# Four-layer forward pass: gated delta rule, windowed attention, mixed block, PEER

A Trainium2 kernel in Tile, and a series of changes to it. Each change is traced through the code, then its result is given.

The kernel keeps the residual stream transposed in the SBUF tile hT, as 8 blocks of 128 channels by 256 tokens, and sends it through gdn, ffn, swa, mix and peer. Each projection loads weights by DMA, splits weights and activations into high and low F32R parts, and sums three TensorE products per block in PSUM; VectorE and ScalarE then scale, normalise and evacuate the sums. The strings GDN, SWA, MIX and PEER list the steps of a phase, and play calls them in that order so that independent work can interleave. PSUM is split into the pools pp (2 slots), pm (2) and pa (4), with acc4 taking all of pa for a long accumulation. Tile generates every semaphore from the recorded reads and writes, and a tag's slot passes on only when all accessors of its earlier tile are done.

## The inputs

The reference program's inputs, by name, type and shape:

~~~text
x: float32 [1, 256, 1024]
a_norm_w: float32 [1, 1024]
a_w_in: float32 [1, 1024, 6176]
a_conv_w: float32 [1, 4, 4096]
a_a_log: float32 [1, 16]
a_dt_bias: float32 [1, 16]
a_out_norm_w: float32 [1, 128]
a_w_out: float32 [1, 2048, 1024]
kv_norm_w: float32 [1024]
w_kv: float32 [1024, 512]
b_norm_w: float32 [1, 1024]
b_w_q: float32 [1, 1024, 1024]
b_sinks: float32 [1, 16]
b_w_o: float32 [1, 1024, 1024]
rel_bias_table: float32 [32, 16]
ffn_norm_w: float32 [2, 1024]
ffn_w_up: float32 [2, 1024, 5632]
ffn_conv_w: float32 [2, 3, 5632]
ffn_conv_b: float32 [2, 5632]
ffn_w_down: float32 [2, 2816, 1024]
final_norm_w: float32 [1024]
norm1_g_2: float32 [1, 1024]
w_in_2: float32 [1, 1024, 5632]
conv_dw_w_2: float32 [1, 31, 1024]
conv_dw_b_2: float32 [1, 1024]
conv_ln_g_2: float32 [1, 1024]
conv_ln_b_2: float32 [1, 1024]
conv_w_pw_2: float32 [1, 1024, 1024]
attn_sink_2: float32 [1, 16]
attn_w_o_2: float32 [1, 1024, 1024]
w_out_2: float32 [1, 1024, 1024]
norm2_g_2: float32 [1, 1024]
peer_w_query_2: float32 [1, 1024, 2048]
peer_sub_keys_2: float32 [1, 2, 128, 128]
peer_u_2: float32 [1, 16384, 1024]
peer_v_2: float32 [1, 16384, 1024]
final_g_2: float32 [1024]
~~~

## The kernel

This version passes the check below. Parts that the changes do not touch are left out, as marked.

~~~python
import math
from contextlib import ExitStack
import numpy as np
import concourse.bass as bass
import concourse.tile as tile
from concourse import mybir
from concourse._compat import with_exitstack
F32 = mybir.dt.float32
F32R = mybir.dt.float32r
U32 = mybir.dt.uint32
BF16 = mybir.dt.bfloat16
F16 = mybir.dt.float16
AF = mybir.ActivationFunctionType
ALU = mybir.AluOpType
AX = mybir.AxisListType
PSUM = bass.MemoryType.PSUM
DRAM = bass.MemoryType.DRAM
P = 128
T = 256
D = 1024
DB = D // P
EPS = 1e-6
NEG = -1e30
C_U, C_NEG = 0, 128
C_MX = 256
C_N = 320
def shape_constants():
    c = np.zeros((P, C_N), np.float32)
    p = np.arange(P)[:, None]
    f = np.arange(P)[None, :]
    c0 = np.concatenate([p == f, f + 0 * p], axis=1).astype(np.float32)
    c[:, C_U : C_U + P] = p <= f
    c[:, C_NEG : C_NEG + P] = np.where(p <= f, 0.0, NEG)
    r, g = p % 64, np.arange(64)[None, :]
    c[:, C_MX : C_MX + 64] = (r >= 32) & (g < 32)
    qi = np.arange(P)[:, None, None]
    qb = np.arange(2)[None, :, None]
    ki = np.arange(T)[None, None, :]
    dist = np.abs(qb * P + qi - ki)
    dd = np.where(dist <= 128, dist, 1e33).astype(np.float32).reshape(P, 2 * T)
# ... lines 41 to 44 left out
    large = 16 + (np.log(np.maximum(n, 1) / 16.0) / math.log(128 / 16) * 16).astype(np.int32)
    bucket = np.where(n < 16, n, np.minimum(large, 31))
    oh = np.zeros((33, 383), np.float32)
    oh[bucket, m] = ok
    oh[32] = np.where(ok, 0.0, NEG)
    return {"c_head": c0, "c_main": c, "c_dist": dd, "c_rel": oh}
GDN = "d0 d1 d2 z0 p0 d3 p1 p2 p3 v1 b0 z2 v0 i0 s1 z1 s0 z3 o1 v2 v3 i2 o0 s2 s3 o2 o3"
SWA = "q2 q0 S0 S1 P0 q1 S3 S2 P1 S4 P3 o0 P2 P4 q3 S5 o1 S7 P7 S6 P5 P6 o2 o3"
MIX = ("q0 c0 d0 q3 c1 d1 g4 k0 q2 S1 S0 q1 P0 c2 d2 S2 P1 S3 P2 g0 S4 g6 P3 P4 g5 S5 S6 P5 S7 P6 o0 P7 c3 d3 g7 o1 g1 "
       "o2 L0 o3 s12 s8 a0")
PEER = " ".join([f"q{i} k{i}" for i in range(8)] + [f"T{i}" for i in range(8)] + [f"u{i}" for i in range(32)])
NW = [0, 0, 2, 1]
AHEAD = 4
KQ, XP = 3, 2
class Net:
    def __init__(self, ctx, tc, I, out, upto=1023, dbg=None):
        self.ctx, self.tc, self.nc, self.I, self.out = ctx, tc, tc.nc, I, out
        self.upto, self.dbg = upto, dbg
        e = ctx.enter_context
        self.c0 = e(tc.tile_pool(name="c0", bufs=1))
        self.xp = e(tc.tile_pool(name="xp", bufs=1))
        self.sp = e(tc.tile_pool(name="sp", bufs=2))
        self.dp = e(tc.tile_pool(name="dp", bufs=1, space=DRAM))
        self.pp = e(tc.tile_pool(name="pp", bufs=2, space=PSUM))
        self.pm = e(tc.tile_pool(name="pm", bufs=2, space=PSUM))
        self.pa = e(tc.tile_pool(name="pa", bufs=4, space=PSUM))
        self.uid = self.nwide = 0
        self.credit = AHEAD
        self.wide = False
        self.x = None
    def nm(self, s):
        self.uid += 1
        return f"{s}_{self.uid}"
    def t(self, pool, shape, tag, dt=F32, **kw):
        return pool.tile(shape, dt, tag=tag, name=self.nm(tag), **kw)
    def ps(self, which="pm"):
        if which == "pp" and self.credit:
            which = ("pp", "pp", "pa", "pa", "pa", "pa")[self.nwide % 6]
            self.nwide += 1
            self.credit -= 1
        elif which == "pp" and self.wide:
            self.nwide += 1
            which = ("pp", "pa", "pa")[self.nwide % 3]
        pool = {"pp": self.pp, "pm": self.pm, "pa": self.pa}[which]
        return self.t(pool, [P, 512], which)
    def setup(self):
        nc, I, cp = self.nc, self.I, self.cp
        head = self.t(self.c0, [P, 2 * P], "c_head")
        nc.sync.dma_start(head, I["c_head"])
        self.ident, self.iota = head[:, 0:P], head[:, P:]
        self.hT = self.t(cp, [P, DB, T], "hT")
        self.c = self.t(cp, [P, C_N], "c_main")
        self.ones = self.t(self.c0, [P, 1], "ones")
        nc.vector.memset(self.ones, 1.0)
        warm = self.t(self.sp, [P, 1], "warm")
        nc.scalar.copy(warm, self.ones)
        def vec(a):
            return a.rearrange("a (r c) -> (a r) c", c=P)
        with self.tc.tile_pool(name="setup", bufs=1) as st:
            xt = self.t(st, [P, 2, D], "xt")
            nrow = self.t(st, [P, P], "rows", bufs=4)
            nc.sync.dma_start(nrow[0:DB, :], vec(I["a_norm_w"]))
            for b in range(2):
                nc.sync.dma_start(xt[:, b, :], I["x"][0, b * P : (b + 1) * P, :])
            nc.scalar.dma_start(self.c, I["c_main"])
            self.ahead = {}
            if self.upto & 1:
                w = I["a_w_in"][0]
                self.ab = self.wsplit(w[:, 6144:6176].rearrange("(k p) c -> p k c", p=P), DB, 32)
                f = next(f for f in GDN.split() if f[0] in "pvz")
                c0 = dict(p=1024, v=2048, z=4096)[f[0]] + (256 if f[0] == "p" else 512) * int(f[1])
                self.ahead = {(c0, kh): self.colhalf(w, c0, kh) for kh in range(2)}
            def xtrans():
                for kb in range(0, DB, 2):
                    pt = self.ps()
                    for k2 in range(2):
                        for b in range(2):
                            nc.tensor.transpose(
                                pt[:, k2 * T + b * P : k2 * T + (b + 1) * P],
                                xt[:, b, (kb + k2) * P : (kb + k2 + 1) * P], self.ident)
                    nc.vector.tensor_copy(self.hT[:, kb : kb + 2, :], pt.rearrange("p (k t) -> p k t", k=2))
            def rows(parts, key, queues=(nc.scalar,)):
                n = sum(a.shape[0] for a in parts)
                rt = self.t(st, [P, P], "rows", bufs=4)
                at = 0
                for i, a in enumerate(parts):
                    o = rt[at : at + a.shape[0], :]
                    queues[i % len(queues)].dma_start(o.rearrange("k (a r) -> k a r", a=4) if len(a.shape) > 2 else o, a)
                    at += a.shape[0]
                return rowcols(rt, n, key)
            def rowcols(rt, n, key):
                pt = self.ps()
                nc.tensor.transpose(pt[:, :n], rt[:n, :], self.ident[:n, :n])
                ct = self.t(cp, [P, n], "cols" + key)
                nc.vector.tensor_copy(ct, pt[:, :n])
                return ct
# ... lines 141 to 166 left out
            lo, hi = rows([dw[0:128]], "dw0"), rows([dw[128:248]], "dw1")
            self.dw = [(lo if j < 16 else hi)[:, (j % 16) * 8 : (j % 16) * 8 + 8] for j in range(31)]
    def wsplit(self, src, a, b):
        nc = self.nc
        raw = self.t(self.wp, [P, a, b], "raw")
        nc.sync.dma_start(raw, src)
        wh = self.t(self.wp, [P, a, b], "wh", F32R)
        nc.scalar.copy(wh, raw)
        wl = self.t(self.wp, [P, a, b], "wl", F32R)
        nc.gpsimd.tensor_sub(wl, raw, wh.bitcast(F32))
        return wh, wl
    def mm3(self, out, wh, wl, xh, xl, start, stop, skip=False):
        mm = self.nc.tensor.matmul
        mm(out, wh, xh, start=start, stop=False, skip_group_check=skip)
        mm(out, wh, xl, start=False, stop=False, skip_group_check=skip)
        mm(out, wl, xh, start=False, stop=stop, skip_group_check=skip)
    def colhalf(self, w, c0, kh):
        src = w[kh * 512 : (kh + 1) * 512, c0 : c0 + 256]
        return self.wsplit(src.rearrange("(k p) c -> p k c", p=P), 4, 256)
    def proj(self, w, c0, x):
        ps = self.ps("pp")
        for kh in range(2):
            wh, wl = self.ahead.pop((c0, kh), None) or self.colhalf(w, c0, kh)
            for m in range(2):
                for k in range(4):
                    s, kk = slice(m * P, (m + 1) * P), kh * 4 + k
                    self.mm3(ps[:, m * T : (m + 1) * T], wh[:, k, s], wl[:, k, s], x[0][:, kk, :], x[1][:, kk, :],
                             kk == 0 and m == 0, kk == DB - 1, True)
        return ps.rearrange("p (m t) -> p m t", m=2)
    def acc4(self):
        self.wide = False
        return [self.ps("pa") for _ in range(4)]
    def kouter(self, acc, w, k, xh, xl, start, stop):
        wh, wl = self.wsplit(w[k * P : (k + 1) * P, :].unsqueeze(1), 1, D)
        for m in range(8):
            s = slice(m * P, (m + 1) * P)
            o = acc[m // 2][:, (m % 2) * T : (m % 2 + 1) * T]
            self.mm3(o, wh[:, 0, s], wl[:, 0, s], xh, xl, start and m % 2 == 0, stop, True)
    def residual(self, acc, w=None, pool=None):
        x = self.pair(pool) if w is not None else None
        for i in range(4):
            h = self.hT[:, 2 * i : 2 * i + 2, :]
            self.nc.vector.tensor_add(h, acc[i].rearrange("p (m t) -> p m t", m=2), h)
            if x:
                for k in (2 * i, 2 * i + 1):
                    self.split_block(x, self.hT[:, k, :], w, k)
        self.x = x
    def rowcast(self, out, col):
        self.nc.tensor.matmul(out, col.to_broadcast([P, P]), self.ident, start=True, stop=True)
    def tokstat(self, src, pool, tag, square=True, w=None):
        nc = self.nc
        q = self.t(pool, [P, 4, T], tag, bufs=2)
        if square:
            q2 = self.t(pool, [P, 4, T], tag, bufs=2)
            for i, o in enumerate((q, q2)):
                if w is None:
                    nc.scalar.activation(o, src[:, 4 * i : 4 * i + 4, :], AF.Square)
                else:
                    for k in range(4):
                        kk = 4 * i + k
                        nc.scalar.activation(o[:, k, :], src[:, kk, :], AF.Square, scale=w[:, kk : kk + 1])
            nc.vector.tensor_add(q, q, q2)
        else:
            nc.vector.tensor_add(q, src[:, 0:4, :], src[:, 4:8, :])
        nc.vector.tensor_add(q[:, 0:2, :], q[:, 0:2, :], q[:, 2:4, :])
        ps = self.ps()
        for b in range(2):
            for k in range(2):
                nc.tensor.matmul(ps[:, b : b + 1], q[:, k, b * P : (b + 1) * P], self.ones[:, 0:1],
                                 start=k == 0, stop=k == 1)
        return ps[:, 0:2]
    def rcol(self, ms, tag="rcol"):
        nc = self.nc
        col = self.t(self.sp, [P, 2], tag)
        nc.vector.tensor_scalar(col, ms, 1.0 / D, EPS, op0=ALU.mult, op1=ALU.add)
        nc.gpsimd.tensor_tensor(col, col, self.mhalf().to_broadcast([P, 2]), op=ALU.pow)
        return col
    def rrow(self, col, pool=None, tag="rrow"):
        pr = self.ps()
        for b in range(2):
            self.rowcast(pr[:, b * P : (b + 1) * P], col[:, b : b + 1])
        row = self.t(pool or self.sp, [P, T], tag)
        self.nc.vector.tensor_copy(row, pr[:, :T])
        return row
    def rstd(self, src, pool, tag):
        col = self.rcol(self.tokstat(src, pool, tag))
        return col, self.rrow(col)
    def mhalf(self):
        if not hasattr(self, "_mh"):
            self._mh = self.t(self.c0, [P, 2], "mhalf")
            self.nc.vector.memset(self._mh[:, 0:1], -0.5)
            self.nc.vector.memset(self._mh[:, 1:2], 0.5)
        return self._mh[:, 0:1]
    def phalf(self):
        self.mhalf()
        return self._mh[:, 1:2]
    def pair(self, pool=None):
        return [self.t(pool or self.xp, [P, DB, T], tag, F32R) for tag in ("xh", "xl")]
    def split_block(self, x, src, w, k):
        nc = self.nc
        nc.scalar.activation(x[0][:, k, :], src, AF.Copy, scale=w[:, k : k + 1])
        nc.vector.scalar_tensor_tensor(x[1][:, k, :], src, w[:, k : k + 1], x[0][:, k, :].bitcast(F32),
                                       op0=ALU.mult, op1=ALU.subtract)
    def split_scaled(self, src, w, pool=None):
        x = self.pair(pool)
        for k in range(DB):
            self.split_block(x, src[:, k, :], w, k)
        return x
    def input(self, w):
        x, self.x = self.x or self.split_scaled(self.hT, w), None
        return x
    def bc(self, row, m=2):
        return row.unsqueeze(1).to_broadcast([P, m, T])
    def gdn(self):
# ... lines 281 to 283 left out
        gp = self.ctx_gdn.enter_context(tc.tile_pool(name="gdn", bufs=1))
        g2 = self.ctx_gdn.enter_context(tc.tile_pool(name="gdn2", bufs=1))
        t = self.t
        rcol, rrow = self.rstd(self.hT, g2, "dt")
        def cc(a, n):
            return self.c[:, a : a + n]
# ... lines 290 to 342 left out
        st = dict(x=x, rrow=rrow, gp=gp, g2=g2, g=g, gc=gc, beta=beta, ekd=ekd, neg=neg, w_in=w_in, grp={},
                  scr=[t(self.dp, [P, 8, P], f"scrn{i}") for i in range(4)])
        def inverse(g0, st):
            self.wide = False
            for _ in zip(*[self.gdn_inverse(grp, st) for grp in (g0, g0 + 1)]):
                pass
        self.play(GDN, **{c: lambda i, f=f: f(i, st) for c, f in dict(
            d=self.gdn_decay, p=self.gdn_prep, b=self.gdn_blocks, z=self.gdn_z, v=self.gdn_v, i=inverse, s=self.gdn_scan,
            o=self.gdn_out).items()})
        acc = self.acc4()
        for k in range(0, 16, 2):
            src = st["grp"][k // 4]["o"].rearrange("p h b c -> p h (b c)")[:, k % 4 : k % 4 + 2, :]
            ohl = t(g2, [P, 2, 2, T], "dt", F32R, bufs=2)
            nc.scalar.copy(ohl[:, 0], src)
            nc.vector.tensor_sub(ohl[:, 1], src, ohl[:, 0].bitcast(F32))
            for kk in range(2):
                self.kouter(acc, I["a_w_out"][0], k + kk, ohl[:, 0, kk, :], ohl[:, 1, kk, :], k + kk == 0,
                            k + kk == 15)
        self.residual(acc, self.v["ffn_norm_w"][:, 0:8])
    def gdn_conv(self, grp, c0, st, dst):
        nc, g2 = self.nc, st["g2"]
        ps = self.proj(st["w_in"], c0, st["x"])
        xp = self.t(g2, [P, 2, 3 + T], "xpad", bufs=XP)
        nc.vector.memset(xp[:, :, 0:3], 0.0)
        nc.vector.tensor_mul(xp[:, :, 3:], ps, self.bc(st["rrow"]))
        for m in range(2):
            blk = c0 // P + m
            w = [self.aconv[:, j, blk : blk + 1] for j in range(4)]
            if c0 >= 2048:
                nc.scalar.mul(dst[:, m, :], xp[:, m, 0:T], w[0])
            else:
                nc.vector.tensor_scalar_mul(dst[:, m, :], xp[:, m, 0:T], w[0])
            for j in range(1, 4):
                nc.vector.scalar_tensor_tensor(dst[:, m, :], xp[:, m, j : j + T], w[j], dst[:, m, :],
                                               op0=ALU.mult, op1=ALU.add)
        nc.scalar.activation(dst, dst, AF.Silu)
    def gdn_decay(self, grp, st):
        nc, gp, c, t = self.nc, st["gp"], self.c, self.t
        at = t(gp, [P, 8, P], f"at{grp}")
        dt = at.rearrange("p (h b) c -> p h b c", b=2)
        qd = t(gp, [P, 4, P], f"qd{grp}")
        for h in range(0, 4, 2):
            ps = self.ps()
            blk = [(2 * h2 + b, 4 * grp + h + h2, dt[:, h + h2, b, :], b) for h2 in range(2) for b in range(2)]
            for i, hh, _, b in blk:
                nc.tensor.matmul(ps[:, i * P : (i + 1) * P], st["g"][:, b, hh : hh + 1].to_broadcast([P, P]),
                                 c[:, C_U : C_U + P], start=True, stop=True)
            nc.scalar.activation(qd[:, h : h + 2, :], ps.rearrange("p (h b c) -> p h b c", h=2, b=2)[:, :, 1, :],
                                 AF.Exp)
# ... lines 392 to 394 left out
        nc.scalar.activation(dt, dt, AF.Exp)
        st["grp"][grp] = dict(at=at, qd=qd)
    def gdn_prep(self, grp, st):
        nc, g2, gp, c = self.nc, st["g2"], st["gp"], self.c
        t = self.t
        hs = slice(4 * grp, 4 * grp + 4)
        at, qd = st["grp"][grp]["at"], st["grp"][grp]["qd"]
        dt = at.rearrange("p (h b) c -> p h b c", b=2)
        kq = t(g2, [P, 2, 2, T], "kq", bufs=KQ)
        self.gdn_conv(grp, 1024 + 256 * grp, st, kq[:, 0])
        self.gdn_conv(grp, 256 * grp, st, kq[:, 1])
        ps = self.ps()
        for w in range(2):
            sq = t(g2, [P, 2, T], "vn", bufs=2)
            nc.scalar.activation(sq, kq[:, w], AF.Square)
            for h in range(2):
                for b in range(2):
                    i = w * 4 + h * 2 + b
                    nc.tensor.matmul(ps[:, i : i + 1], sq[:, h, b * P : (b + 1) * P], self.ones[:, 0:1],
                                     start=True, stop=True)
        ss = t(gp, [P, 2, 2, 2], f"ss{grp}")
        ssf = ss.rearrange("p w h b -> p (w h b)")
# ... lines 417 to 449 left out
        for h in range(2):
            nc.tensor.transpose(ps[:, h * P : (h + 1) * P], kq[:, 0, h, 0:P], self.ident)
        for h in range(4):
            hh = 4 * grp + h
            nc.scalar.activation(kd[:, h, :], ps[:, (h // 2) * P : (h // 2 + 1) * P], AF.Copy,
                                 scale=st["ekd"][:, hh : hh + 1])
        k1 = t(gp, [P, 2, P], f"k1{grp}")
        nc.scalar.copy(k1, kq[:, 0, :, P:])
        for h in range(2):
            nc.gpsimd.tensor_tensor(qd[:, 2 * h : 2 * h + 2, :], kq[:, 1, h, P:].unsqueeze(1).to_broadcast([P, 2, P]),
                                    qd[:, 2 * h : 2 * h + 2, :], op=ALU.mult)
        st["grp"][grp].update(nb=nb, kd=kd, k1=k1, cf=cf, irk=irk, rq=rq)
    def gdn_blocks(self, _, st):
        nc, g2 = self.nc, st["g2"]
        m, x = [self.t(g2, [P, 32, 32], "kq", bufs=KQ) for _ in range(2)]
        for grp in range(4):
            src = st["scr"][grp]
            for k in range(4):
                p = 32 * grp + 8 * k
                view = bass.AP(tensor=src.tensor, offset=src.offset + k * (32 * 8 * P + 32),
                               ap=[[P, 8], [8 * P, 32], [1, 32]])
                nc.sync.dma_start(m[p : p + 8], view)
        tmp = self.t(g2, [P, 32 * 32], "dt", bufs=2)
        xf = x.rearrange("p s c -> p (s c)")
        nc.gpsimd.memset(xf, 0.0)
        nc.gpsimd.memset(xf[:, 0:1024:33], 1.0)
        for c in range(1, 32):
            w = tmp[:, : c * c].rearrange("p (x s) -> p x s", x=c)
            nc.vector.tensor_tensor(w, m[:, 0:c, c].unsqueeze(1).to_broadcast([P, c, c]),
                                    x[:, 0:c, 0:c].rearrange("p s x -> p x s"), op=ALU.mult)
            nc.vector.tensor_reduce(x[:, c, 0:c], w, axis=AX.X, op=ALU.add)
        scr = self.t(self.dp, [P, 32, 32], "scrt")
        nc.sync.dma_start(scr, x)
        st["blocks"] = scr
    def gdn_inverse(self, grp, st):
# ... lines 485 to 497 left out
        def pairs(l, r, js=(0, 1)):
            pv = self.ps("pa").rearrange("p (a c) -> p a c", a=8)
            for a in range(8):
                for j in js:
                    nc.tensor.matmul(pv[half[j], a], l(j, a), r(j, a), start=True, stop=True)
            return pv
        def of(u):
            return lambda j, a: u[half[j], a]
# ... lines 506 to 514 left out
        for a in range(8):
            nc.tensor.matmul(ps[hi, a], nb[lo, a, hi], tm[lo, a], start=True, stop=True)
        nc.scalar.copy(xx[hi], ps[hi])
        yield
        ps = self.ps("pa").rearrange("p (a c) -> p a c", a=8)
        for a in range(8):
            nc.tensor.matmul(ps[lo, a], xx[hi, a], tt[hi, a, hi], start=True, stop=True)
        nc.scalar.copy(tt[lo, :, hi], ps[lo])
        yield
    def gdn_v(self, grp, st):
        nc, g2 = self.nc, st["g2"]
        t, q = self.t, st["grp"][grp]
        v = t(g2, [P, 4, T], "kq", bufs=KQ)
        for i in range(2):
            self.gdn_conv(grp, 2048 + 512 * grp + 256 * i, st, v[:, 2 * i : 2 * i + 2, :])
        vt = t(g2, [P, 2, 4, P], "vt", bufs=4)
        for b in range(2):
            ps = self.ps()
            for h in range(4):
                nc.tensor.transpose(ps[:, h * P : (h + 1) * P], v[:, h, b * P : (b + 1) * P], self.ident)
            for h in range(2):
                o, r = vt[:, b, 2 * h : 2 * h + 2, :].rearrange("p h d -> p (h d)"), q["irk"][:, 2 * h + b : 2 * h + b + 1]
                nc.scalar.mul(o, ps[:, 2 * h * P : (2 * h + 2) * P], r)
        q["vt"] = vt
    def gdn_scan(self, grp, st):
        nc, g2 = self.nc, st["g2"]
        t, q = self.t, st["grp"][grp]
        tt, cf, at, vt = q["tt"], q["cf"], q["at"], q["vt"]
        S = q["kd"]
        q["on"] = vt
        def heads(f):
            ps = self.ps()
            for h in range(4):
                ops = f(h)
                for i, (l, r) in enumerate(ops):
                    nc.tensor.matmul(ps[:, h * P : (h + 1) * P], l, r, start=i == 0, stop=i == len(ops) - 1)
            return ps.rearrange("p (h e) -> p h e", h=4)
        def new_v(b):
            vn = t(g2, [P, 4, P], "vn", bufs=2)
            ps = heads(lambda h: [(tt[:, 2 * h + b, :], vt[:, b, h, :])])
            nc.vector.tensor_tensor(vn, ps, cf[:, :, b].unsqueeze(2).to_broadcast([P, 4, P]), op=ALU.mult)
            return vn
# ... lines 557 to 583 left out
    def gdn_z(self, grp, st):
        nc = self.nc
        z = st["grp"][grp]["z"] = self.t(st["g2"], [P, 4, T], "z", bufs=4)
        for i in range(2):
            ps = self.proj(st["w_in"], 4096 + 512 * grp + 256 * i, st["x"])
            zz = z[:, 2 * i : 2 * i + 2, :]
            nc.vector.tensor_mul(zz, ps, self.bc(st["rrow"]))
            nc.scalar.activation(zz, zz, AF.Silu)
    def gdn_out(self, grp, st):
        nc, q = self.nc, st["grp"][grp]
        o = q["o"] = q["at"].rearrange("p (h b) c -> p h b c", b=2)
        for b in range(2):
            ps = self.ps()
            for h in range(4):
                nc.tensor.transpose(ps[:, h * P : (h + 1) * P], q["on"][:, b, h, :], self.ident)
            nc.vector.scalar_tensor_tensor(o[:, :, b, :], ps.rearrange("p (h t) -> p h t", h=4),
                                           self.v["a_out_norm_w"], q["z"][:, :, b * P : (b + 1) * P],
                                           op0=ALU.mult, op1=ALU.mult)
    def ffn(self, l, nxt, hook=None):
# ... lines 603 to 606 left out
        with tc.tile_pool(name=f"ffn{l}", bufs=2) as fp:
# ... lines 608 to 611 left out
            def lower(i, gh, gl):
                nonlocal acc
                if acc is None:
                    acc = self.acc4()
                for kk in range(2):
                    self.kouter(acc, down, 2 * i + kk, gh[:, kk, :], gl[:, kk, :], i + kk == 0, i == 10 and kk == 1)
# ... lines 618 to 647 left out
    def peer_input(self):
        nc, t = self.nc, self.t
        w = self.v["norm2_g_2"]
        if not self.x:
            self.xq = ExitStack()
            xq = self.xq.enter_context(self.tc.tile_pool(name="xq", bufs=1, side="right", reuse_waits="tile"))
# ... lines 654 to 656 left out
        with self.tc.tile_pool(name="tp", bufs=1, side="right", reuse_waits="tile") as tp:
# ... lines 658 to 710 left out
        def top16(v, i, src):
            nc.vector.max(v[:, 0:8], src)
            nc.vector.max_index(i[:, 0:8], v[:, 0:8], src)
            nc.vector.match_replace(src, v[:, 0:8], src, -3e38)
            nc.vector.max(v[:, 8:16], src)
            nc.vector.max_index(i[:, 8:16], v[:, 8:16], src)
# ... lines 717 to 786 left out
    def peer(self):
# ... lines 788 to 791 left out
        xh, xl = self.pq
        tile_ = dict(reuse_waits="tile")
        with tc.tile_pool(name="ba", bufs=1, **tile_) as ba, tc.tile_pool(name="us", bufs=3, **tile_) as us, \
                tc.tile_pool(name="gp", bufs=1, **tile_) as gp, ExitStack() as late:
# ... lines 796 to 815 left out
            def u_pair(j, buf):
                ps = self.ps("pp")
                for i in range(2):
                    u_block(j + i, ps[:, i * T : (i + 1) * T])
                nc.scalar.activation(buf[:, j % J0 : j % J0 + 2, :], ps.rearrange("p (j t) -> p j t", j=2), AF.Gelu)
            self.wide, self.nwide = True, NW[1]
            with tc.tile_pool(name="kp", bufs=2, side="right", **tile_) as kp:
# ... lines 823 to 834 left out
                self.play(PEER, q=lambda h: self.peer_scores(us, kp, st, h), k=lambda h: self.peer_topk(kp, st, h),
                          T=lambda i: self.peer_tables(kp, st, i), u=lambda j: u_pair(2 * j, bufa))
            self.xq.close()
            bufb = t(late.enter_context(tc.tile_pool(name="bb", bufs=1, side="right", **tile_)),
                     [P, P - J0, T], "bufb")
            def gates(t0, lo, buf, bank):
                tk = slice(t0, t0 + 4)
                a = t(gp, [P, P, 4], "ga", BF16, bufs=2)
# ... lines 843 to 897 left out
            for b in range(2):
# ... lines 899 to 906 left out
                for f in range(2):
                    c = slice(f * 512, (f + 1) * 512)
                    nc.vector.scalar_tensor_tensor(xr[b][:, c], xr[b][:, c], o, fg[:, c], op0=ALU.mult, op1=ALU.mult)
                    nc.sync.dma_start(self.out[0, b * P : (b + 1) * P, c], xr[b][:, c])
    def heads_q(self, w, c0, x, row8, qT, i):
        ps = self.proj(w, c0 + 256 * i, x)
        self.nc.vector.tensor_mul(qT[:, 2 * i : 2 * i + 2, :], ps, self.bc(row8))
    def heads_kv(self, w, ck, cv, x, row, col, kT, v):
        nc = self.nc
        nc.vector.tensor_mul(kT[:, 0], self.proj(w, ck, x), self.bc(row))
        nc.sync.dma_start(kT[0:64, 1], kT[64:128, 0])
        nc.sync.dma_start(kT[64:128, 1], kT[0:64, 0])
        ps = self.ps("pp")
        for kh in range(2):
            wh, wl = self.colhalf(w, cv, kh)
            for b in range(2):
                s = slice(b * P, (b + 1) * P)
                for k in range(4):
                    o, kk = ps[:, b * T : (b + 1) * T], kh * 4 + k
                    self.mm3(o, x[0][:, kk, s], x[1][:, kk, s], wh[:, k, :], wl[:, k, :],
                             kk == 0 and b == 0, kk == DB - 1, True)
        for b in range(2):
            nc.scalar.activation(v[:, b, :], ps[:, b * T : (b + 1) * T], AF.Copy, scale=col[:, b : b + 1])
    def scores(self, a, unit):
        nc, t, ap = self.nc, self.t, a["pool"]
        kv, n = unit // 2, unit % 2
        k0, kn = a["keys"](n)
        sc = t(ap, [P, 2, 2, kn], f"sc{kn}")
        for u in range(2):
            s = slice(64 * u, 64 * u + 64)
            ps = self.ps("pp")
            for i in range(2):
                nc.tensor.matmul(ps[:, i * kn : (i + 1) * kn], a["qT"][s, 2 * kv + i, n * P : (n + 1) * P],
                                 a["kT"][s, (kv + u) % 2, kv // 2, k0 : k0 + kn], start=True, stop=True)
            a["bias"](n, sc[:, u], ps[:, : 2 * kn].rearrange("p (i k) -> p i k", i=2), 4 * kv + u)
        m = t(ap, [P, 2, 2], "m", bufs=4)
        nc.vector.tensor_reduce(m, sc, axis=AX.X, op=ALU.max)
        sk = a["sink"][:, 4 * kv : 4 * kv + 4].rearrange("p (i u) -> p u i", u=2)
        nc.vector.tensor_tensor(m, m, sk, op=ALU.max)
        es = t(ap, [P, 2, 2], "es", bufs=4)
        nc.vector.tensor_sub(es, sk, m)
        nc.vector.tensor_scalar_mul(m, m, -1.0)
        nc.scalar.activation(es, es, AF.Exp)
        den = t(ap, [P, 2, 2], "den", bufs=4)
        for u in range(2):
            for i in range(2):
                nc.scalar.activation(sc[:, u, i, :], sc[:, u, i, :], AF.Exp, bias=m[:, u, i : i + 1],
                                     accum_out=den[:, u, i : i + 1])
        nc.vector.tensor_add(den, den, es)
        nc.vector.reciprocal(den, den)
        a[unit] = sc, den
    def values(self, a, unit):
        nc, t, ap = self.nc, self.t, a["pool"]
        kv, n = unit // 2, unit % 2
        k0, kn = a["keys"](n)
        sc, den = a.pop(unit)
        pT = t(ap, [P, kn // P, 4, P], f"pT{kn}", bufs=a["pbufs"])
        for b in range(kn // P):
            ps = self.ps("pm")
            for g in range(4):
                nc.tensor.transpose(ps[:, g * P : (g + 1) * P], sc[:, g % 2, g // 2, b * P : (b + 1) * P],
                                    self.ident)
            nc.scalar.copy(pT[:, b].rearrange("p g q -> p (g q)"), ps)
        ps = self.ps("pm")
        for g in range(4):
            for b in range(kn // P):
                nc.tensor.matmul(ps[:, g * 64 : (g + 1) * 64], pT[:, b, g, :],
                                 a["v"][:, k0 // P + b, kv * 64 : (kv + 1) * 64],
                                 start=b == 0, stop=b == kn // P - 1)
        nc.vector.tensor_tensor(a["otok"][:, n, 4 * kv : 4 * kv + 4, :].rearrange("p (i u) d -> p i u d", u=2),
                                ps[:, 0:256].rearrange("p (i u d) -> p i u d", i=2, u=2),
                                den.rearrange("p u i -> p i u").unsqueeze(3).to_broadcast([P, 2, 2, 64]),
                                op=ALU.mult)
    def out_kv(self, a, kv):
        nc = self.nc
        if kv == 0:
            a["acc"] = self.acc4()
        ps = self.ps("pm")
        of = a["otok"].rearrange("p n h d -> p n (h d)")
        for k in range(2):
            for n in range(2):
                nc.tensor.transpose(ps[:, k * T + n * P : k * T + (n + 1) * P],
                                    of[:, n, (2 * kv + k) * P : (2 * kv + k + 1) * P], self.ident)
        pv = ps.rearrange("p (k t) -> p k t", k=2)
        oh = self.t(a["pool"], [P, 2, T], "aoh", F32R)
        ol = self.t(a["pool"], [P, 2, T], "aol", F32R)
        nc.scalar.copy(oh, pv)
        nc.vector.tensor_tensor(ol, pv, oh.bitcast(F32), op=ALU.subtract)
        for kk in range(2):
            self.kouter(a["acc"], a["w"], 2 * kv + kk, oh[:, kk, :], ol[:, kk, :], kv + kk == 0, kv == 3 and kk == 1)
# ... lines 997 to 1021 left out
    def sinks(self, pool, a):
        sk = self.t(pool, [P, 16], "sink")
        self.nc.scalar.dma_start(sk, a.to_broadcast([P, 16]))
        return sk
    def play(self, order, **steps):
        for s in order.split():
            steps[s[0]](int(s[1:]))
    def swa(self, bias):
        nc, tc, I, t = self.nc, self.tc, self.I, self.t
        xk = self.input(self.v["kv_norm_w"])
        with tc.tile_pool(name="swa", bufs=1) as ap1, tc.tile_pool(name="swa2", bufs=3) as ap:
# ... lines 1033 to 1041 left out
            def addbias(n, dst, ps, h0):
                b = bias[:, h0 : h0 + 3 : 2, :] if n else bias[:, h0 : h0 + 3 : 2, P:]
                nc.vector.tensor_tensor(dst, ps, b, op=ALU.add)
            a = dict(pool=ap, keys=lambda n: (0, T) if n else (0, P), qT=qT, kT=kT, v=v, sink=sink, bias=addbias,
                     otok=t(ap1, [P, 2, 16, 64], "otok"), w=I["b_w_o"][0], pbufs=2)
            self.play(SWA, q=lambda i: self.heads_q(I["b_w_q"][0], 0, xb, row8, qT, i),
                      S=lambda u: self.scores(a, u), P=lambda u: self.values(a, u), o=lambda i: self.out_kv(a, i))
            self.residual(a["acc"], self.v["ffn_norm_w"][:, 8:16])
    def mix(self):
# ... lines 1051 to 1054 left out
        with tc.tile_pool(name="mix", bufs=1, reuse_waits="tile") as mp, \
                tc.tile_pool(name="mix2", bufs=2, reuse_waits="tile") as ap:
            r1 = self.rcol(self.tokstat(self.hT, ap, "sc256"), "r1")
            ms = t(self.sp, [P, 2], "ms")
            nc.vector.tensor_mul(ms, self.tokstat(self.hT, ap, "sc256", w=wf), r1)
            nc.vector.tensor_mul(ms, ms, r1)
            rcol = self.rcol(ms)
            nc.vector.tensor_mul(rcol, rcol, r1)
            rrow = self.rrow(rcol)
            up = t(mp, [P, DB, 15 + T + 15], "upad")
            nc.vector.memset(up[:, :, 0:15], 0.0)
            nc.vector.memset(up[:, :, 15 + T :], 0.0)
            cv = t(mp, [P, DB, T], "conv")
            dist = t(mp, [P, 2, T], "dist")
            nc.scalar.dma_start(dist, I["c_dist"].rearrange("p (b k) -> p b k", b=2))
            sink = self.sinks(mp, I["attn_sink_2"])
            row8 = t(mp, [P, T], "row8")
            nc.vector.tensor_scalar_mul(row8, rrow, 0.125)
            kT, v = t(mp, [P, 2, 2, T], "kT"), t(mp, [P, 2, T], "v")
            qT = t(mp, [P, DB, T], "qT")
            gates = t(mp, [P, 16, T], "gates")
            def conv(i):
                conv1(2 * i)
                conv1(2 * i + 1)
            def conv1(m):
                o = t(ap, [P, T], "tap")
                w = [self.dw[j][:, m : m + 1] for j in range(31)]
                b = self.v["conv_dw_b_2"][:, m : m + 1]
                nc.scalar.activation(o, up[:, m, 0:T], AF.Identity, scale=w[0], bias=b)
                for j in range(1, 31):
                    nc.vector.scalar_tensor_tensor(o if j < 30 else cv[:, m, :], up[:, m, j : j + T], w[j], o,
                                                   op0=ALU.mult, op1=ALU.add)
            def conv_in(i):
                dst = up[:, 2 * i : 2 * i + 2, 15 : 15 + T]
                nc.vector.tensor_mul(dst, self.proj(w_in, 256 * i, x), self.bc(rrow))
                sg = t(ap, [P, 2, T], "sg")
                nc.vector.tensor_mul(sg, self.proj(w_in, 1024 + 256 * i, x), self.bc(rrow))
                nc.scalar.activation(sg, sg, AF.Sigmoid)
                nc.vector.tensor_mul(dst, dst, sg)
            def alibi(n, dst, ps, h0):
                for i in range(2):
                    slope = 2.0 ** (-8.0 * (h0 + 2 * i + 1) / 16)
                    nc.vector.scalar_tensor_tensor(dst[:, i], dist[:, n], -slope, ps[:, i], op0=ALU.mult, op1=ALU.add)
            def gate(i):
                nc.vector.tensor_mul(gates[:, 2 * i : 2 * i + 2, :], self.proj(w_in, 3584 + 256 * i, x), self.bc(rrow))
            def sig(i):
                nc.scalar.activation(gates[:, i : i + 4, :], gates[:, i : i + 4, :], AF.Sigmoid)
            att = gates[:, 8:, :]
            def attention(_):
                for i in range(4):
                    s = slice(2 * i, 2 * i + 2)
                    nc.vector.tensor_mul(att[:, s, :], a["acc"][i].rearrange("p (m t) -> p m t", m=2), att[:, s, :])
            def center(_):
                mu = t(self.sp, [P, 2], "mu")
                nc.vector.tensor_scalar_mul(mu, self.tokstat(cv, ap, "sc256", square=False), 1.0 / D)
                row = self.rrow(mu, ap)
                for k in range(0, DB, 4):
                    nc.vector.tensor_tensor(cv[:, k : k + 4, :], cv[:, k : k + 4, :], self.bc(row, 4),
                                            op=ALU.subtract)
            a = dict(pool=ap, keys=lambda n: (0, T), qT=qT, kT=kT, v=v, sink=sink, bias=alibi,
                     otok=t(mp, [P, 2, 16, 64], "otok"), w=I["attn_w_o_2"][0], pbufs=1)
            self.wide, self.nwide = True, NW[3]
            self.play(MIX, c=conv_in, d=conv, k=lambda _: self.heads_kv(w_in, 3072, 3328, x, rrow, rcol, kT, v),
                      q=lambda i: self.heads_q(w_in, 2048, x, row8, qT, i), g=gate, s=sig,
                      S=lambda u: self.scores(a, u), P=lambda u: self.values(a, u), o=lambda i: self.out_kv(a, i),
                      a=attention, L=center)
            _, vrow = self.rstd(cv, ap, "sc256")
            row = self.rrow(r1, ap, "sc256")
            for k in range(DB):
                nc.vector.scalar_tensor_tensor(self.hT[:, k, :], self.hT[:, k, :], wf[:, k : k + 1], row,
                                               op0=ALU.mult, op1=ALU.mult)
            y = self.pair()
            for k in range(0, DB, 2):
                s = slice(k, k + 2)
                nc.vector.tensor_mul(cv[:, s, :], cv[:, s, :], self.bc(vrow))
                for kk in (k, k + 1):
                    nc.scalar.activation(cv[:, kk, :], cv[:, kk, :], AF.Silu,
                                         scale=self.v["conv_ln_g_2"][:, kk : kk + 1],
                                         bias=self.v["conv_ln_b_2"][:, kk : kk + 1])
                self.split2(y, cv[:, s, :], s)
            def late():
                gate(2)
                gate(3)
                sig(0)
                sig(4)
            acc = self.rows8(I["conv_w_pw_2"][0], y, 1, late)
            y = self.pair()
            for i in range(4):
                s = slice(2 * i, 2 * i + 2)
                nc.vector.tensor_mul(gates[:, s, :], acc[i].rearrange("p (m t) -> p m t", m=2), gates[:, s, :])
                nc.vector.tensor_add(att[:, s, :], att[:, s, :], gates[:, s, :])
                self.split2(y, att[:, s, :], s)
            self.xq = ExitStack()
            xq = self.xq.enter_context(tc.tile_pool(name="xq", bufs=1, side="right", reuse_waits="tile"))
            self.residual(self.rows8(I["w_out_2"][0], y), self.v["norm2_g_2"], xq)
    def split2(self, x, src, s):
        self.nc.scalar.copy(x[0][:, s, :], src)
        self.nc.vector.tensor_sub(x[1][:, s, :], src, x[0][:, s, :].bitcast(F32))
    def rows8(self, w, x, at=None, hook=None):
        acc = self.acc4()
        for k in range(DB):
            if k == at:
                hook()
            self.kouter(acc, w, k, x[0][:, k, :], x[1][:, k, :], k == 0, k == DB - 1)
        return acc
    def dump(self, name, tile_):
        if self.dbg and name in self.dbg:
            self.nc.sync.dma_start(self.dbg[name], tile_)
    def run(self):
        up, tc, v = self.upto, self.tc, None
        with tc.tile_pool(name="cp", bufs=1) as self.cp, tc.tile_pool(name="wp", bufs=4) as self.wp:
            self.setup()
            v = self.v
            if up & 1:
                with ExitStack() as s:
                    self.ctx_gdn = s
                    self.gdn()
                self.dump("h1", self.hT)
            with tc.tile_pool(name="rel", bufs=1) as rp:
                bias, step = self.rel_bias(rp)
                if up & 2:
                    self.ffn(0, v["kv_norm_w"], step)
                    self.dump("h2", self.hT)
                if up & 4:
                    if not up & 2:
# ... lines 1180 to 1195 left out
@with_exitstack
def fused_kernel(ctx, tc, I, out, upto=1023, dbg=None):
    Net(ctx, tc, I, out, upto, dbg).run()
_INS = [
# ... lines 1200 to 1205 left out
def kernel(**inputs):
# ... lines 1207 to 1212 left out
    for name, a in feed.items():
        arrays[f"in_{name}_dram"] = a
        args[name] = nc.dram_tensor(f"in_{name}_dram", a.shape, mybir.dt.from_np(a.dtype), kind="ExternalInput").ap()
    out = nc.dram_tensor("out_0_dram", (1, T, D), F32, kind="ExternalOutput").ap()
# ... lines 1217 to 1221 left out
~~~

## The check

Each version is built for the chip and then run in the instruction-level simulator with its race detector on. The run must end, and the outputs must be finite and agree with the reference within bounds. A version can fail by a data race (a PSUM bank conflict among them), a semaphore race, a deadlock, NaN or inf, wrong values, a read of memory that it has not written, or a refusal by the build. The simulator fills memory that was never written with NaN and refuses most reads of bytes that still belong to an earlier tile. Tile gives a tile its slot at its first write; tiles of one tag take their slots in the order in which the code first writes them, while other ready work may be reordered; a deadlock over slots is found when the kernel is built.

## Change 1, to the kernel above

~~~diff
--- before.py
+++ after.py
@@ -48,14 +48,14 @@
     oh[bucket, m] = ok
     oh[32] = np.where(ok, 0.0, NEG)
     return {"c_head": c0, "c_main": c, "c_dist": dd, "c_rel": oh}
-GDN = "d0 d1 d2 z0 p0 d3 p1 p2 p3 v1 b0 z2 v0 i0 s1 z1 s0 z3 o1 v2 v3 i2 o0 s2 s3 o2 o3"
+GDN = "d0 d1 d2 d3 p0 p1 p2 p3 z0 z1 b0 z2 z3 v0 i0 v1 s0 s1 v3 o1 v2 o0 i2 s2 s3 o2 o3"
 SWA = "q2 q0 S0 S1 P0 q1 S3 S2 P1 S4 P3 o0 P2 P4 q3 S5 o1 S7 P7 S6 P5 P6 o2 o3"
-MIX = ("q0 c0 d0 q3 c1 d1 g4 k0 q2 S1 S0 q1 P0 c2 d2 S2 P1 S3 P2 g0 S4 g6 P3 P4 g5 S5 S6 P5 S7 P6 o0 P7 c3 d3 g7 o1 g1 "
+MIX = ("q0 c0 q3 c1 g4 k0 q2 S1 S0 q1 P0 c2 S2 P1 S3 P2 g0 S4 g6 P3 P4 g5 S5 S6 P5 S7 P6 o0 P7 c3 g7 o1 g1 "
        "o2 L0 o3 s12 s8 a0")
 PEER = " ".join([f"q{i} k{i}" for i in range(8)] + [f"T{i}" for i in range(8)] + [f"u{i}" for i in range(32)])
 NW = [0, 0, 2, 1]
 AHEAD = 4
-KQ, XP = 3, 2
+KQ, XP = 2, 2
 class Net:
     def __init__(self, ctx, tc, I, out, upto=1023, dbg=None):
         self.ctx, self.tc, self.nc, self.I, self.out = ctx, tc, tc.nc, I, out
@@ -107,13 +107,11 @@
             for b in range(2):
                 nc.sync.dma_start(xt[:, b, :], I["x"][0, b * P : (b + 1) * P, :])
             nc.scalar.dma_start(self.c, I["c_main"])
-            self.ahead = {}
+            self.ahead = []
             if self.upto & 1:
                 w = I["a_w_in"][0]
                 self.ab = self.wsplit(w[:, 6144:6176].rearrange("(k p) c -> p k c", p=P), DB, 32)
-                f = next(f for f in GDN.split() if f[0] in "pvz")
-                c0 = dict(p=1024, v=2048, z=4096)[f[0]] + (256 if f[0] == "p" else 512) * int(f[1])
-                self.ahead = {(c0, kh): self.colhalf(w, c0, kh) for kh in range(2)}
+                self.ahead = [self.colhalf(w, 1024, kh) for kh in range(2)]
             def xtrans():
                 for kb in range(0, DB, 2):
                     pt = self.ps()
@@ -186,7 +184,7 @@
     def proj(self, w, c0, x):
         ps = self.ps("pp")
         for kh in range(2):
-            wh, wl = self.ahead.pop((c0, kh), None) or self.colhalf(w, c0, kh)
+            wh, wl = self.ahead.pop(0) if self.ahead else self.colhalf(w, c0, kh)
             for m in range(2):
                 for k in range(4):
                     s, kk = slice(m * P, (m + 1) * P), kh * 4 + k
@@ -1073,10 +1071,7 @@
             kT, v = t(mp, [P, 2, 2, T], "kT"), t(mp, [P, 2, T], "v")
             qT = t(mp, [P, DB, T], "qT")
             gates = t(mp, [P, 16, T], "gates")
-            def conv(i):
-                conv1(2 * i)
-                conv1(2 * i + 1)
-            def conv1(m):
+            def conv(m):
                 o = t(ap, [P, T], "tap")
                 w = [self.dw[j][:, m : m + 1] for j in range(31)]
                 b = self.v["conv_dw_b_2"][:, m : m + 1]
@@ -1091,6 +1086,8 @@
                 nc.vector.tensor_mul(sg, self.proj(w_in, 1024 + 256 * i, x), self.bc(rrow))
                 nc.scalar.activation(sg, sg, AF.Sigmoid)
                 nc.vector.tensor_mul(dst, dst, sg)
+                conv(2 * i)
+                conv(2 * i + 1)
             def alibi(n, dst, ps, h0):
                 for i in range(2):
                     slope = 2.0 ** (-8.0 * (h0 + 2 * i + 1) / 16)
@@ -1114,7 +1111,7 @@
             a = dict(pool=ap, keys=lambda n: (0, T), qT=qT, kT=kT, v=v, sink=sink, bias=alibi,
                      otok=t(mp, [P, 2, 16, 64], "otok"), w=I["attn_w_o_2"][0], pbufs=1)
             self.wide, self.nwide = True, NW[3]
-            self.play(MIX, c=conv_in, d=conv, k=lambda _: self.heads_kv(w_in, 3072, 3328, x, rrow, rcol, kT, v),
+            self.play(MIX, c=conv_in, k=lambda _: self.heads_kv(w_in, 3072, 3328, x, rrow, rcol, kT, v),
                       q=lambda i: self.heads_q(w_in, 2048, x, row8, qT, i), g=gate, s=sig,
                       S=lambda u: self.scores(a, u), P=lambda u: self.values(a, u), o=lambda i: self.out_kv(a, i),
                       a=attention, L=center)
~~~

The change reorders GDN, sets KQ to 2, turns ahead into a list that proj pops in order, and moves the depthwise convolution from the d steps of MIX into conv_in. Two things are to be checked: whether the two entries of ahead hold the columns that the first proj asks for, and whether two kq slots serve m and x of gdn_blocks together with the tiles around them.

`self.ahead` holds `self.colhalf(w, 1024, kh)` for kh 0 and 1. In the new GDN the steps d0 to d3 come first, and p0 is the first step whose printed body projects: `self.gdn_conv(grp, 1024 + 256 * grp, st, kq[:, 0])` with grp 0 asks for column 1024. proj pops entry 0 at kh 0 and entry 1 at kh 1, then finds the list empty and loads for itself. The columns agree.

Each kq tile of p0 to p3 has its readers inside gdn_prep, so both slots come free after p3. b0 then takes both, 4 KiB each, for m and x, and needs no third. m is last read by the multiply at c = 31 and x by `nc.sync.dma_start(scr, x)`; neither waits for v0 or v1, which follow and take the freed slots. No circle forms.

The convolution now runs inside conv_in: c0 to c3 call conv on blocks 0 to 7, each after `nc.vector.tensor_mul(dst, dst, sg)` and all ahead of L0.

Verdict: it passes the check.

Result: the version passed the check.

## Change 2, on top of change 1

~~~diff
--- before.py
+++ after.py
@@ -55,7 +55,6 @@
 PEER = " ".join([f"q{i} k{i}" for i in range(8)] + [f"T{i}" for i in range(8)] + [f"u{i}" for i in range(32)])
 NW = [0, 0, 2, 1]
 AHEAD = 4
-KQ, XP = 2, 2
 class Net:
     def __init__(self, ctx, tc, I, out, upto=1023, dbg=None):
         self.ctx, self.tc, self.nc, self.I, self.out = ctx, tc, tc.nc, I, out
@@ -360,7 +359,7 @@
     def gdn_conv(self, grp, c0, st, dst):
         nc, g2 = self.nc, st["g2"]
         ps = self.proj(st["w_in"], c0, st["x"])
-        xp = self.t(g2, [P, 2, 3 + T], "xpad", bufs=XP)
+        xp = self.t(g2, [P, 2, 3 + T], "xpad", bufs=2)
         nc.vector.memset(xp[:, :, 0:3], 0.0)
         nc.vector.tensor_mul(xp[:, :, 3:], ps, self.bc(st["rrow"]))
         for m in range(2):
@@ -398,7 +397,7 @@
         hs = slice(4 * grp, 4 * grp + 4)
         at, qd = st["grp"][grp]["at"], st["grp"][grp]["qd"]
         dt = at.rearrange("p (h b) c -> p h b c", b=2)
-        kq = t(g2, [P, 2, 2, T], "kq", bufs=KQ)
+        kq = t(g2, [P, 2, 2, T], "kq", bufs=2)
         self.gdn_conv(grp, 1024 + 256 * grp, st, kq[:, 0])
         self.gdn_conv(grp, 256 * grp, st, kq[:, 1])
         ps = self.ps()
@@ -459,7 +458,7 @@
         st["grp"][grp].update(nb=nb, kd=kd, k1=k1, cf=cf, irk=irk, rq=rq)
     def gdn_blocks(self, _, st):
         nc, g2 = self.nc, st["g2"]
-        m, x = [self.t(g2, [P, 32, 32], "kq", bufs=KQ) for _ in range(2)]
+        m, x = [self.t(g2, [P, 32, 32], "kq", bufs=2) for _ in range(2)]
         for grp in range(4):
             src = st["scr"][grp]
             for k in range(4):
@@ -522,7 +521,7 @@
     def gdn_v(self, grp, st):
         nc, g2 = self.nc, st["g2"]
         t, q = self.t, st["grp"][grp]
-        v = t(g2, [P, 4, T], "kq", bufs=KQ)
+        v = t(g2, [P, 4, T], "kq", bufs=2)
         for i in range(2):
             self.gdn_conv(grp, 2048 + 512 * grp + 256 * i, st, v[:, 2 * i : 2 * i + 2, :])
         vt = t(g2, [P, 2, 4, P], "vt", bufs=4)
@@ -1086,8 +1085,6 @@
                 nc.vector.tensor_mul(sg, self.proj(w_in, 1024 + 256 * i, x), self.bc(rrow))
                 nc.scalar.activation(sg, sg, AF.Sigmoid)
                 nc.vector.tensor_mul(dst, dst, sg)
-                conv(2 * i)
-                conv(2 * i + 1)
             def alibi(n, dst, ps, h0):
                 for i in range(2):
                     slope = 2.0 ** (-8.0 * (h0 + 2 * i + 1) / 16)
@@ -1111,7 +1108,7 @@
             a = dict(pool=ap, keys=lambda n: (0, T), qT=qT, kT=kT, v=v, sink=sink, bias=alibi,
                      otok=t(mp, [P, 2, 16, 64], "otok"), w=I["attn_w_o_2"][0], pbufs=1)
             self.wide, self.nwide = True, NW[3]
-            self.play(MIX, c=conv_in, k=lambda _: self.heads_kv(w_in, 3072, 3328, x, rrow, rcol, kT, v),
+            self.play(MIX, c=conv_in, d=conv, k=lambda _: self.heads_kv(w_in, 3072, 3328, x, rrow, rcol, kT, v),
                       q=lambda i: self.heads_q(w_in, 2048, x, row8, qT, i), g=gate, s=sig,
                       S=lambda u: self.scores(a, u), P=lambda u: self.values(a, u), o=lambda i: self.out_kv(a, i),
                       a=attention, L=center)
~~~

The change replaces KQ and XP by the literal 2, removes the two conv calls from conv_in, and passes conv to play as step d. Two things are to be checked: whether every use of KQ and XP has its literal once the names are gone, and whether the steps in MIX write all blocks of cv before center reads them.

KQ was used at the tile calls of tag kq in gdn_prep, gdn_blocks and gdn_v, and XP at the xpad call in gdn_conv. All four now carry bufs=2, the value both names had in the version it starts from, so the tags stay consistent and the slot counts stand. This place holds.

The MIX of the version it starts from reads `q0 c0 q3 c1 g4 k0 q2 S1 S0 q1 P0 c2 S2`, and its remaining tokens hold no d either. play calls `steps[s[0]](int(s[1:]))` for the tokens it finds, so binding `d=conv` issues nothing. The two calls in conv_in were the ones that ran conv on blocks 2 * i and 2 * i + 1, and they are gone. None of the 8 blocks of cv gets its last tap.

L0 runs center, whose tokstat begins with `nc.vector.tensor_add(q, src[:, 0:4, :], src[:, 4:8, :])` on cv. It reads bytes of the conv tile that no instruction has written and that earlier tiles last held. A chip would take its mean from that old data.

Verdict: it reads memory that it has not written, or goes out of bounds.

Result: the version read memory that it had not written, or went out of bounds.

~~~text
RuntimeError: Attempt to read data for sbuf tensor conv_1299_9421 (id: 1056) accessed memory that's potentially conflicting with
  - bias_512_3618 (line 78, id: 382)
  - xpad_1260_9139 (line 78, id: 1021)
  - cv0_1261_9142 (line 78, id: 1022)
  - xpad_1269_9210 (line 78, 
~~~

## Change 3, on top of change 1

~~~diff
--- before.py
+++ after.py
@@ -48,14 +48,14 @@
     oh[bucket, m] = ok
     oh[32] = np.where(ok, 0.0, NEG)
     return {"c_head": c0, "c_main": c, "c_dist": dd, "c_rel": oh}
-GDN = "d0 d1 d2 d3 p0 p1 p2 p3 z0 z1 b0 z2 z3 v0 i0 v1 s0 s1 v3 o1 v2 o0 i2 s2 s3 o2 o3"
+GDN = "d0 d1 d2 z0 p0 d3 p1 p2 p3 v1 b0 z2 v0 i0 s1 z1 s0 z3 o1 v2 v3 i2 o0 s2 s3 o2 o3"
 SWA = "q2 q0 S0 S1 P0 q1 S3 S2 P1 S4 P3 o0 P2 P4 q3 S5 o1 S7 P7 S6 P5 P6 o2 o3"
 MIX = ("q0 c0 q3 c1 g4 k0 q2 S1 S0 q1 P0 c2 S2 P1 S3 P2 g0 S4 g6 P3 P4 g5 S5 S6 P5 S7 P6 o0 P7 c3 g7 o1 g1 "
        "o2 L0 o3 s12 s8 a0")
 PEER = " ".join([f"q{i} k{i}" for i in range(8)] + [f"T{i}" for i in range(8)] + [f"u{i}" for i in range(32)])
 NW = [0, 0, 2, 1]
 AHEAD = 4
-KQ, XP = 2, 2
+KQ, XP = 3, 2
 class Net:
     def __init__(self, ctx, tc, I, out, upto=1023, dbg=None):
         self.ctx, self.tc, self.nc, self.I, self.out = ctx, tc, tc.nc, I, out
~~~

The change replaces the GDN order with one in which z0 precedes p0 and v1 precedes b0, and raises KQ to 3. Two things are to be checked: whether the weights that proj pops first from ahead are the columns its first caller names, and whether the kq slots suffice for v1 followed by m and x of gdn_blocks.

In the version it starts from, `self.ahead = [self.colhalf(w, 1024, kh) for kh in range(2)]` carries no column key, and proj takes `self.ahead.pop(0)` whatever its c0 is. The new GDN begins d0 d1 d2 z0 p0. gdn_z for group 0 calls proj with `4096 + 512 * grp + 256 * i`, so c0 is 4096 at i = 0. That call pops both halves and multiplies x by columns 1024 to 1279, which belong to p0. The shapes are equal, so nothing in the build objects. At i = 1 the list is empty and 4352 is loaded correctly; p0 later loads 1024 for itself.

Blocks 0 and 1 of z for group 0 thus hold the SiLU of the wrong projection. gdn_out multiplies them into o, and kouter spreads those two blocks through a_w_out over all tokens and channels of hT.

For kq, v1's v is last read by the transposes in gdn_v, while m and x need two of three slots, so no wait closes. The output is finite but wrong.

Verdict: it gives wrong values.

Result: the version gave wrong values.

~~~text
output 0 (1, 256, 1024): relative error 1.205e+00 (under 2e-2 is asked for); farthest at (0, 151, 255): -16.723663330078125 for 22.877038955688477
~~~

## Change 4, to the kernel above

~~~diff
--- before.py
+++ after.py
@@ -932,13 +932,14 @@
         kv, n = unit // 2, unit % 2
         k0, kn = a["keys"](n)
         sc = t(ap, [P, 2, 2, kn], f"sc{kn}")
+        ps = [self.ps("pp") for _ in range(2)]
+        for i in range(2):
+            for u in range(2):
+                s = slice(64 * u, 64 * u + 64)
+                nc.tensor.matmul(ps[u][:, i * kn : (i + 1) * kn], a["qT"][s, 2 * kv + i, n * P : (n + 1) * P],
+                                 a["kT"][s, (kv + u) % 2, kv // 2, k0 : k0 + kn], start=True, stop=True)
         for u in range(2):
-            s = slice(64 * u, 64 * u + 64)
-            ps = self.ps("pp")
-            for i in range(2):
-                nc.tensor.matmul(ps[:, i * kn : (i + 1) * kn], a["qT"][s, 2 * kv + i, n * P : (n + 1) * P],
-                                 a["kT"][s, (kv + u) % 2, kv // 2, k0 : k0 + kn], start=True, stop=True)
-            a["bias"](n, sc[:, u], ps[:, : 2 * kn].rearrange("p (i k) -> p i k", i=2), 4 * kv + u)
+            a["bias"](n, sc[:, u], ps[u][:, : 2 * kn].rearrange("p (i k) -> p i k", i=2), 4 * kv + u)
         m = t(ap, [P, 2, 2], "m", bufs=4)
         nc.vector.tensor_reduce(m, sc, axis=AX.X, op=ALU.max)
         sk = a["sink"][:, 4 * kv : 4 * kv + 4].rearrange("p (i u) -> p u i", u=2)
~~~

The change makes scores take both PSUM tiles first, issue the four matmuls alternating between the two partition halves, and then apply the bias to each tile. Two things are to be checked: whether both ps tiles can hold slots at once in every phase that calls scores, and whether each tile's first product survives the later start=True matmul into the same bank.

Each tile from ps is [P, 512] fp32, one 2 KiB bank. With credit spent in gdn and wide false, both tiles come from pp, which has 2 slots. With wide true, consecutive calls draw on pp and pa, at most two from pa's 4. acc4 clears wide before the accumulators fill pa: in MIX every S precedes o0, and in SWA the later S5, S7 and S6 draw on pp alone. A slot's previous tile is read by code that stands earlier, and each bias add needs only matmuls issued before it, so no circle closes.

For one u, i = 0 writes columns 0 to kn and i = 1 columns kn to 2 * kn, at most 512. The PSUM page of the Trainium skill states that a first matmul clears the has_written bits of its bank and quadrants but not the data. No later matmul accumulates into the first columns, so that product stays until `a["bias"]` reads it. The alternating halves, partitions 0 to 63 and 64 to 127, go to ps[0] and ps[1], which are separate banks.

Verdict: it passes the check.

Result: the version passed the check.

## Change 5, to the kernel above

~~~diff
--- before.py
+++ after.py
@@ -1073,10 +1073,7 @@
             kT, v = t(mp, [P, 2, 2, T], "kT"), t(mp, [P, 2, T], "v")
             qT = t(mp, [P, DB, T], "qT")
             gates = t(mp, [P, 16, T], "gates")
-            def conv(i):
-                conv1(2 * i)
-                conv1(2 * i + 1)
-            def conv1(m):
+            def conv(m):
                 o = t(ap, [P, T], "tap")
                 w = [self.dw[j][:, m : m + 1] for j in range(31)]
                 b = self.v["conv_dw_b_2"][:, m : m + 1]
~~~

The change removes the wrapper that ran conv1 on blocks 2 * i and 2 * i + 1, and renames conv1 to conv, which takes one block index. Two things are to be checked: whether each block of up that conv reads has been written by conv_in, and whether the d steps in MIX write all DB blocks of cv before center.

conv_in at step c with index i writes blocks 2 * i and 2 * i + 1 of up. In MIX d0 follows c0 and reads block 0, d1 follows c1 and reads block 1, and d2 and d3 read blocks 2 and 3, both written by c1. Every block of up that conv reads is written, so this place holds.

MIX has four d tokens, d0, d1, d2 and d3, and play passes their numbers straight to conv. conv now takes a block index, and its last tap writes `cv[:, m, :]` for that m only. Blocks 0 to 3 of cv are written and blocks 4 to 7 are not, while DB is 1024 / 128 = 8.

L0 calls center, whose tokstat with square=False issues `nc.vector.tensor_add(q, src[:, 0:4, :], src[:, 4:8, :])`. Its second operand is exactly blocks 4 to 7 of cv. center's subtraction into those blocks comes after this read, so the bytes still hold what earlier tiles left, and a chip would average stale data.

Verdict: it reads memory that it has not written, or goes out of bounds.

Result: the version read memory that it had not written, or went out of bounds.

~~~text
RuntimeError: Attempt to read data for sbuf tensor conv_1299_9421 (id: 1056) accessed memory that's potentially conflicting with
  - cv0_1235_8934 (line 79, id: 998)
  - cv0_1261_9142 (line 79, id: 1022)
  - cv1_1270_9213 (line 79, id: 1030)
~~~

## Change 6, on top of change 1

~~~diff
--- before.py
+++ after.py
@@ -55,7 +55,7 @@
 PEER = " ".join([f"q{i} k{i}" for i in range(8)] + [f"T{i}" for i in range(8)] + [f"u{i}" for i in range(32)])
 NW = [0, 0, 2, 1]
 AHEAD = 4
-KQ, XP = 2, 2
+KQ, XP = 3, 2
 class Net:
     def __init__(self, ctx, tc, I, out, upto=1023, dbg=None):
         self.ctx, self.tc, self.nc, self.I, self.out = ctx, tc, tc.nc, I, out
@@ -107,7 +107,7 @@
             for b in range(2):
                 nc.sync.dma_start(xt[:, b, :], I["x"][0, b * P : (b + 1) * P, :])
             nc.scalar.dma_start(self.c, I["c_main"])
-            self.ahead = []
+            self.ahead = {}
             if self.upto & 1:
                 w = I["a_w_in"][0]
                 self.ab = self.wsplit(w[:, 6144:6176].rearrange("(k p) c -> p k c", p=P), DB, 32)
~~~

The change raises KQ from 2 to 3 and initialises ahead as an empty dictionary in place of an empty list. Two things are to be checked: whether ahead is a list whenever proj reaches ahead.pop(0), and whether the third kq slot fits in SBUF beside the other tiles live during gdn.

The empty dictionary is assigned just ahead of `if self.upto & 1:`. Inside that branch `self.ahead = [self.colhalf(w, 1024, kh) for kh in range(2)]` replaces it with a list of two. proj evaluates `self.ahead.pop(0) if self.ahead else self.colhalf(w, c0, kh)`. With the branch taken, pop(0) acts on a list, and once that is empty colhalf is called. With the branch not taken, the empty dictionary is false and pop is never reached. p0 is still the first to project, at column 1024, so the popped halves are its own.

A kq slot holds 1024 fp32 values, 4 KiB per partition, so the tag grows from 8 to 12 KiB. The kernel printed at the top declares `KQ, XP = 3, 2` with the same kq, xpad, vt, z and dt calls, so this is the demand for which its pools already have room. All three kq call sites read KQ, so the tag has one count, and a further slot adds no new wait between the kq tiles, m, x and v.

Verdict: it passes the check.

Result: the version passed the check.

## Change 7, to the kernel above

~~~diff
--- before.py
+++ after.py
@@ -51,11 +51,12 @@
 GDN = "d0 d1 d2 z0 p0 d3 p1 p2 p3 v1 b0 z2 v0 i0 s1 z1 s0 z3 o1 v2 v3 i2 o0 s2 s3 o2 o3"
 SWA = "q2 q0 S0 S1 P0 q1 S3 S2 P1 S4 P3 o0 P2 P4 q3 S5 o1 S7 P7 S6 P5 P6 o2 o3"
 MIX = ("q0 c0 d0 q3 c1 d1 g4 k0 q2 S1 S0 q1 P0 c2 d2 S2 P1 S3 P2 g0 S4 g6 P3 P4 g5 S5 S6 P5 S7 P6 o0 P7 c3 d3 g7 o1 g1 "
-       "o2 L0 o3 s12 s8 a0")
+       "o2 L0 o3 s12 s8 a0 N0 R0 w0 g2 g3 s0 s4 w1 w2 w3 w4 w5 w6 w7 E0")
 PEER = " ".join([f"q{i} k{i}" for i in range(8)] + [f"T{i}" for i in range(8)] + [f"u{i}" for i in range(32)])
 NW = [0, 0, 2, 1]
 AHEAD = 4
 KQ, XP = 3, 2
+LN = "ln"
 class Net:
     def __init__(self, ctx, tc, I, out, upto=1023, dbg=None):
         self.ctx, self.tc, self.nc, self.I, self.out = ctx, tc, tc.nc, I, out
@@ -1106,42 +1107,48 @@
                     nc.vector.tensor_mul(att[:, s, :], a["acc"][i].rearrange("p (m t) -> p m t", m=2), att[:, s, :])
             def center(_):
                 mu = t(self.sp, [P, 2], "mu")
-                nc.vector.tensor_scalar_mul(mu, self.tokstat(cv, ap, "sc256", square=False), 1.0 / D)
+                nc.vector.tensor_scalar_mul(mu, self.tokstat(cv, ap, LN, square=False), 1.0 / D)
                 row = self.rrow(mu, ap)
                 for k in range(0, DB, 4):
                     nc.vector.tensor_tensor(cv[:, k : k + 4, :], cv[:, k : k + 4, :], self.bc(row, 4),
                                             op=ALU.subtract)
             a = dict(pool=ap, keys=lambda n: (0, T), qT=qT, kT=kT, v=v, sink=sink, bias=alibi,
                      otok=t(mp, [P, 2, 16, 64], "otok"), w=I["attn_w_o_2"][0], pbufs=1)
+            pw = {}
+            def norm(_):
+                _, vrow = self.rstd(cv, ap, LN)
+                pw["y"] = y = self.pair()
+                for k in range(0, DB, 2):
+                    s = slice(k, k + 2)
+                    nc.vector.tensor_mul(cv[:, s, :], cv[:, s, :], self.bc(vrow))
+                    for kk in (k, k + 1):
+                        nc.scalar.activation(cv[:, kk, :], cv[:, kk, :], AF.Silu,
+                                             scale=self.v["conv_ln_g_2"][:, kk : kk + 1],
+                                             bias=self.v["conv_ln_b_2"][:, kk : kk + 1])
+                    self.split2(y, cv[:, s, :], s)
+            def point(k):
+                if k == 0:
+                    pw["acc"] = self.acc4()
+                y = pw["y"]
+                self.kouter(pw["acc"], I["conv_w_pw_2"][0], k, y[0][:, k, :], y[1][:, k, :], k == 0, k == DB - 1)
+            def conv_out(_):
+                for i in range(4):
+                    s = slice(2 * i, 2 * i + 2)
+                    nc.vector.tensor_mul(gates[:, s, :], pw["acc"][i].rearrange("p (m t) -> p m t", m=2),
+                                         gates[:, s, :])
+            def resnorm(_):
+                row = self.rrow(r1, ap, LN)
+                for k in range(DB):
+                    nc.vector.scalar_tensor_tensor(self.hT[:, k, :], self.hT[:, k, :], wf[:, k : k + 1], row,
+                                                   op0=ALU.mult, op1=ALU.mult)
             self.wide, self.nwide = True, NW[3]
             self.play(MIX, c=conv_in, d=conv, k=lambda _: self.heads_kv(w_in, 3072, 3328, x, rrow, rcol, kT, v),
                       q=lambda i: self.heads_q(w_in, 2048, x, row8, qT, i), g=gate, s=sig,
                       S=lambda u: self.scores(a, u), P=lambda u: self.values(a, u), o=lambda i: self.out_kv(a, i),
-                      a=attention, L=center)
-            _, vrow = self.rstd(cv, ap, "sc256")
-            row = self.rrow(r1, ap, "sc256")
-            for k in range(DB):
-                nc.vector.scalar_tensor_tensor(self.hT[:, k, :], self.hT[:, k, :], wf[:, k : k + 1], row,
-                                               op0=ALU.mult, op1=ALU.mult)
-            y = self.pair()
-            for k in range(0, DB, 2):
-                s = slice(k, k + 2)
-                nc.vector.tensor_mul(cv[:, s, :], cv[:, s, :], self.bc(vrow))
-                for kk in (k, k + 1):
-                    nc.scalar.activation(cv[:, kk, :], cv[:, kk, :], AF.Silu,
-                                         scale=self.v["conv_ln_g_2"][:, kk : kk + 1],
-                                         bias=self.v["conv_ln_b_2"][:, kk : kk + 1])
-                self.split2(y, cv[:, s, :], s)
-            def late():
-                gate(2)
-                gate(3)
-                sig(0)
-                sig(4)
-            acc = self.rows8(I["conv_w_pw_2"][0], y, 1, late)
+                      a=attention, L=center, N=norm, w=point, E=conv_out, R=resnorm)
             y = self.pair()
             for i in range(4):
                 s = slice(2 * i, 2 * i + 2)
-                nc.vector.tensor_mul(gates[:, s, :], acc[i].rearrange("p (m t) -> p m t", m=2), gates[:, s, :])
                 nc.vector.tensor_add(att[:, s, :], att[:, s, :], gates[:, s, :])
                 self.split2(y, att[:, s, :], s)
             self.xq = ExitStack()
@@ -1150,11 +1157,9 @@
     def split2(self, x, src, s):
         self.nc.scalar.copy(x[0][:, s, :], src)
         self.nc.vector.tensor_sub(x[1][:, s, :], src, x[0][:, s, :].bitcast(F32))
-    def rows8(self, w, x, at=None, hook=None):
+    def rows8(self, w, x):
         acc = self.acc4()
         for k in range(DB):
-            if k == at:
-                hook()
             self.kouter(acc, w, k, x[0][:, k, :], x[1][:, k, :], k == 0, k == DB - 1)
         return acc
     def dump(self, name, tile_):
~~~

The change turns the tail of mix into MIX steps norm, resnorm, point and conv_out, moves the late gates into MIX, and gives the statistics tiles of center and norm their own tag ln. Two things are to be checked: whether the ln slots fit in SBUF beside the other tiles of mix, and whether g2 and g3 still read a valid x after norm has written its pair y.

A tokstat tile is [P, 4, T] fp32, 4 KiB, so ln adds 2 slots and 8 KiB. With it mix2 takes about 36 KiB and mix 58 KiB; the pairs of xp and xq take 32, the weight tags 3 * 4 * 4 = 48, hT 8. With the small printed tiles that is about 187 KiB, under the roughly 208 KiB usable that the SBUF page of the Trainium skill gives. rrow's ln tile takes the pool's default of 2, equal to tokstat's bufs=2.

g2 and g3 read x after N0 and w0 in code order. A slot is released only after all accessors of its tile, so y cannot overwrite an x those gates still need. The gates need nothing of y: they use x, weights, rrow and a pp tile, while the accumulators hold pa. w0 holds one of four weight slots and leaves three for each projection's two halves, so the gates can go first. s0 and s4 then finish blocks 0 to 7 before E0.

Verdict: it passes the check.

Result: the version passed the check.
